# A change to a kernel

A Trainium2 kernel in raw Bass. Each change is traced through the code before it is run; then its result is given, and at the end why.

## The inputs

From the reference program:

~~~python
D_MODEL = 1024
BATCH = 1
SEQ = 256
DEPTH = 2
CHUNK = 64
MIX_WIDTH = D_MODEL
N_MIXERS = 4
GROUP_WIDTH = MIX_WIDTH // N_MIXERS
POOL_WINDOWS = (2, 4, 8, 16)
POOL_GROUP = GROUP_WIDTH // len(POOL_WINDOWS)
SGU_HEADS = 4
SGU_BLOCK = 128
SGU_HEAD_DIM = GROUP_WIDTH // SGU_HEADS
LRU_BLOCKS = 4
LRU_BLOCK_DIM = GROUP_WIDTH // LRU_BLOCKS
CONV_WIDTH = 4
LRU_C = 8.0
HGRN_HEADS = 4
HGRN_HEAD_DIM = GROUP_WIDTH // HGRN_HEADS
N_IN_SLICES = 9
IN_WIDTH = N_IN_SLICES * GROUP_WIDTH
D_FF = 7 * D_MODEL // 2
N_EXPERTS = 8
TOP_K = 2
N_DENSE = (DEPTH + 1) // 2
N_MOE = DEPTH // 2
EPS = 1e-6
MIN_FORGET = 1e-30
kernel_name = 'hybrid_stream_block'
~~~

The reference program's inputs, by name, type and shape:

~~~text
x: float32 [1, 256, 1024]
c: float32 [1, 1024]
w_mod: float32 [2, 1024, 6144]
b_mod: float32 [2, 6144]
norm_mix: float32 [2, 1024]
norm_ffn: float32 [2, 1024]
norm_final: float32 [1024]
w_in: float32 [2, 1024, 2304]
w_out: float32 [2, 1024, 1024]
pool_w: float32 [2, 4, 64, 64]
pool_scale: float32 [2, 256]
pool_out_norm: float32 [2, 256]
sgu_ws: float32 [2, 4, 128, 128]
sgu_b: float32 [2, 4, 128]
sgu_out_norm: float32 [2, 256]
conv_w: float32 [2, 4, 256]
conv_b: float32 [2, 256]
lru_wa: float32 [2, 4, 64, 64]
lru_ba: float32 [2, 256]
lru_wx: float32 [2, 4, 64, 64]
lru_bx: float32 [2, 256]
lru_lambda: float32 [2, 256]
lru_out_norm: float32 [2, 256]
hgrn_gamma: float32 [2, 256]
hgrn_out_norm: float32 [2, 256]
ffn_w1: float32 [1, 1024, 3584]
ffn_w3: float32 [1, 1024, 3584]
ffn_w2: float32 [1, 3584, 1024]
router_w: float32 [1, 1024, 8]
router_b: float32 [1, 8]
moe_w1: float32 [1, 8, 1024, 3584]
moe_w3: float32 [1, 8, 1024, 3584]
moe_w2: float32 [1, 8, 3584, 1024]
~~~

## The kernel

This version passes the check below. Parts that the changes do not touch are left out, as marked.

~~~python
from contextlib import ExitStack
import concourse.bass as bass
from concourse import mybir
P = 128
D = 1024
KB = D // P
T = 256
TT = T // P
DEPTH = 2
G = 256
CB = G // P
HD = 64
# ... lines 13 to 17 left out
W = 512
# ... lines 19 to 24 left out
C = 16
NC = T // C
CT_ = P // C
# ... lines 28 to 45 left out
COLS = {n: i * G for i, n in enumerate(("pa", "pu", "pv", "px", "pg", "dq", "dfz", "di", "dg"))}
GROUPS = ("dfz", "di", "dq", "px", "pg", "pv", "dg", "pu", "pa")
WIN_ORDER = (3, 2, 1, 4, 0)
MOD_PARTS = ("sh1", "sc1", "sh2", "sc2", "g1", "g2")
MOD_COL = {"sh1": 0, "sc1": 1, "g1": 2, "sh2": 3, "sc2": 4, "g2": 5}
# ... lines 51 to 60 left out
QUARTER = {u: m for m, u in enumerate(QUARTERS)}
# ... lines 62 to 64 left out
WIDE = 2 * W
# ... lines 66 to 76 left out
def last_unit(kind, J):
    return max(2 * i + 1 for i, c in enumerate(MOE_ORDER) if c[:2] == (kind, J))
class Steps:
    def __init__(self, sem, names):
        self.sem, self.names = sem, names
        self.count = 0
        self.index = {n: i + 1 for i, n in enumerate(names)}
    def at(self, name, rep=0):
        return rep * len(self.names) + self.index[name]
    def said(self, name):
        assert self.names[self.count % len(self.names)] == name, (self.names[self.count % len(self.names)], name)
        self.count += 1
# ... lines 89 to 96 stand in the diff
        ("params neg abs min gm gd0 gd1 gs gr p0 p1 c1 lb0 lb1 lbo lbn ls lk0 lk1").split(),
    "pre_a":
        ("c gexp lexp lln").split(),
    "pre_t":
        ("c rows").split(),
    "mod_v":
        ("c0k0 c0k1 c0k2 c0k3 c0k4 c0k5 c0k6 c0k7 c1k0 c1k1 c1k2 c1k3 c1k4 c1k5 c1k6 c1k7").split(),
    "first_v":
        ("c0k0 c0k1 c0k2 c0k3 c0k4 c0k5 c1k0 c1k1 c1k2 c1k3 c1k4 c1k5").split(),
    "mod_t":
        ("sum").split(),
    "mod_e":
        ("add fin").split(),
    "gate_t":
        ("sum").split(),
    "gate_v":
        ("g0 g1").split(),
    "norm_v":
        ("rc0 xn0 rc1 xn1 h2 h3 h6 h7").split(),
    "norm_a":
        ("sq0 rt0 sq1 rt1 h0 h1 h4 h5").split(),
# ... lines 118 to 131 stand in the diff
    "tri_e":
        ("e").split(),
    "tri_q":
        ("q").split(),
    "chain_v":
        ("s").split(),
    "res_v":
        ("r0 r1 r2 r3 r4 r5 r6 r7").split(),
    "ffn_v":
# ... lines 141 to 193 left out
def hybrid_stream_block(nc, a, out):
    ctx = ExitStack()
    with ctx:
        def sb(name, shape, dt=F32):
            return ctx.enter_context(nc.sbuf_tensor(name, shape, dt))
        def sem(name):
            return ctx.enter_context(nc.semaphore(name))
# ... lines 201 to 203 left out
        ring_low = sb("ring_low", [P, RING, KB * W], F32R)
        x = sb("x", [P, TT, D])
        shared = ExitStack()
        h_high = shared.enter_context(nc.sbuf_tensor("h_high", [P, KB, T], F32R))
        shared.close()
        xn = sb("xn", [P, TT, D])
        y_t = xn[:, :, :].rearrange("p t (b c) -> p (t b) c", c=T)
        mod_tmp = sb("mod_tmp", [P, KB])
        mod_col = sb("mod_col", [P, DEPTH * 4, KB])
        gate_row = sb("gate_row", [P, D])
        consts = sb("consts", [P, 7, P])
# ... lines 215 to 220 stand in the diff
        params = sb("params", [P, DEPTH, NROWS])
        c_row = sb("c_row", [KB, P])
        c_act = sb("c_act", [P, KB])
        lru_k = sb("lru_k", [P, DEPTH, 2, CB])
        floor_col = sb("floor_col", [P, DEPTH, 3, CB])
        small = sb("small", [P, 16, 8])
        sgu_bias = sb("sgu_bias", [NH, P])
        norm_s = sb("norm_s", [P, 4, TT])
# ... lines 229 to 231 left out
        shared.enter_context(nc.sbuf_tensor("mod_acc_place", [P, 2, D], F32R))
        tmp_r = shared.enter_context(nc.sbuf_tensor("tmp_r", [P, 14, G * CB], F32R))
# ... lines 234 to 237 left out
        tmp = low.enter_context(nc.sbuf_tensor("tmp", [P, 14, G * CB], F32))
        v_wide = low.enter_context(nc.sbuf_tensor("v_wide", [P, 2, W], F32))
        tri = low.enter_context(nc.sbuf_tensor("tri", [P, C, NC, C], F32))
        state = low.enter_context(nc.sbuf_tensor("state", [P, CB, NC, HD], F32))
# ... lines 242 to 246 left out
        s_full = v_wide[:, :, :].rearrange("p t (h n) -> p t h n", h=NH)
        prow = tmp[0:NROWS, 0, 0:DEPTH * P].rearrange("p (l n) -> p l n", l=DEPTH)
        low.close()
        moe_mem = ExitStack()
        def mb(name, shape, dt=F32):
            return moe_mem.enter_context(nc.sbuf_tensor(name, shape, dt))
# ... lines 253 to 274 left out
        bank = [ctx.enter_context(nc.psum_tensor(f"bank{i}", [P, W], F32)) for i in range(8)]
# ... lines 276 to 295 left out
        mix_v, mix_a, mix_t = steps("mix_v"), steps("mix_a"), steps("mix_t")
# ... lines 297 to 309 left out
        def done(eng, ins, s, name, rep=0):
# ... lines 311 to 407 left out
        def _(eng):
            for n, (key, src, _) in enumerate(chunks):
# ... lines 410 to 418 left out
                if key == ("mod", 0, "sc1", 1):
                    eng.dma_start(dst[:, 0:KB // 2, :], src[:, 0:KB // 2, :]).then_inc(s_early, 16)
                    eng.dma_start(dst[:, KB // 2:, :], src[:, KB // 2:, :]).then_inc(landed[n % RING], 16)
                else:
                    eng.dma_start(dst, src).then_inc(landed[n % RING], 16)
            def load_pass(q):
                for c in range(NE * NCH):
# ... lines 426 to 435 left out
                    if kind == "w2":
                        src = we.rearrange("(b p) n -> p b n", p=P)[:, j * W // P:(j + 1) * W // P, :]
                        dst = place.rearrange("p (b n) -> p b n", n=D)
                    else:
                        cols = len(GROUPS_OF[j]) * W
                        k = KB * W // cols
                        src = we.rearrange("(k p) n -> p k n", p=P)[:, half * k:(half + 1) * k, j * WIDE:j * WIDE + cols]
                        dst = place.rearrange("p (k n) -> p k n", n=cols)
                    eng.dma_start(dst, src).then_inc(landed[(NPRE + c) % RING], 16)
# ... lines 445 to 453 left out
        def _(eng):
            def load_blocks(l):
                for k, w in enumerate((a["pool_w"], a["lru_wa"], a["lru_wx"])):
                    for q in range(2):
                        eng.dma_start(blocks[q * HD:(q + 1) * HD, k, :, q * HD:(q + 1) * HD],
# ... lines 459 to 463 left out
            def load_gate(l, part):
                col = MOD_COL[part] * D
                eng.dma_start(gate_row[:, :], a["b_mod"][l:l + 1, col:col + D].to_broadcast([P, D]))\
                   .then_inc(s_gate, 16)
            consts_made = 0
            def made(ins):
                nonlocal consts_made
                consts_made += 1
                ins.then_inc(s_const, 1)
                eng.wait_ge(s_const, consts_made)
            made(eng.memset(consts[:, :, :], 1.0))
            made(eng.affine_select(out=ident, in_=ident, compare_op=ALU.is_equal, fill=0.0, base=0,
                                   pattern=[[-1, P]], channel_multiplier=1))
            made(eng.affine_select(out=triu, in_=triu, compare_op=ALU.is_ge, fill=0.0, base=0,
                                   pattern=[[1, P]], channel_multiplier=-1))
            made(eng.affine_select(out=before, in_=before, compare_op=ALU.is_ge, fill=0.0, base=-1,
                                   pattern=[[1, P]], channel_multiplier=-1))
            made(eng.affine_select(out=head_ones[:, 0:HD], in_=head_ones[:, 0:HD], compare_op=ALU.is_ge, fill=0.0,
                                   base=HD - 1, pattern=[[0, HD]], channel_multiplier=-1))
            made(eng.affine_select(out=head_ones[:, HD:P], in_=head_ones[:, HD:P], compare_op=ALU.is_ge, fill=0.0,
                                   base=-HD, pattern=[[0, HD]], channel_multiplier=1))
            made(eng.iota(iota_f, [[1, P]], base=0, channel_multiplier=0, allow_small_or_imprecise_dtypes=True))
            made(eng.tensor_copy(head_sel[:, 0:1], head_ones[:, 0:1]))
            made(eng.tensor_copy(head_sel[:, 1:2], head_ones[:, HD:HD + 1]))
            made(eng.memset(eps_col[:, :], EPS))
            assert consts_made == FIRST_CONSTS
            made(eng.memset(scan_keep[:, :], 1.0))
            made(eng.memset(scan_keep[:, 0:T:C], 0.0))
            made(eng.memset(chunk_of[:, :], 1.0))
            made(eng.affine_select(out=chunk_of[:, :], in_=chunk_of[:, :], compare_op=ALU.is_ge, fill=0.0, base=0,
# ... lines 494 to 499 stand in the diff
            made(eng.affine_select(out=row_sel[:, :, :], in_=row_sel[:, :, :], compare_op=ALU.is_ge, fill=0.0,
                                   base=0, pattern=[[P, CB], [1, P]], channel_multiplier=-HD))
            made(eng.memset(x_pad[:, :, :], 0.0))
            made(eng.memset(blocks[:, :, :, :], 0.0))
            made(eng.memset(tri[:, :, :, :], 0.0))
            made(eng.memset(state[:, :, 0, :], 0.0))
            assert consts_made == MIX_CONSTS
            arrived(eng, ("mod", 0, "sc1", 1))
# ... lines 508 to 511 left out
            made(eng.memset(band_a[:, :, :], 1.0))
            for g, win in enumerate(WINDOWS):
                made(eng.memset(band_a[:, g, :], 1.0 / win))
                for t in range(win - 1):
                    made(eng.memset(band_a[:, g, t:t + 1], 1.0 / (t + 1)))
                made(eng.memset(band_b[:, g, :], 1.0 / win))
                for m, n in ((band_a[:, g, :], EDGE), (band_b[:, g, :], P)):
                    made(eng.affine_select(out=m, in_=m, compare_op=ALU.is_ge, fill=0.0, base=0,
                                           pattern=[[1, n]], channel_multiplier=-1))
                    made(eng.affine_select(out=m, in_=m, compare_op=ALU.is_ge, fill=0.0, base=win - 1,
                                           pattern=[[-1, n]], channel_multiplier=1))
                    made(eng.tensor_tensor(m[:, 0:P], m[:, 0:P], ident, ALU.subtract))
            assert consts_made == N_CONSTS
# ... lines 525 to 537 left out
            eng.dma_start(gate_row[:, :], a["norm_final"].rearrange("(o d) -> o d", o=1).to_broadcast([P, D]))\
               .then_inc(s_gate, 16)
        @block.tensor
        def _(eng):
            mm = nc.tensor.matmul
            def row_sum_columns(l, part):
# ... lines 544 to 552 left out
                for k in range(KB):
                    ins = mm(b[:, n * KB + k:n * KB + k + 1], mod_acc[:, n % 2, k * P:(k + 1) * P], ones[:, 0:1],
                             start=not more, stop=True, skip_group_check=more)
                mark(ins.then_inc(mod_t.sem, 1), mod_t, "sum")
            def first_columns(n, half):
                key = ("mod", 0, MOD_PARTS[n], half)
                arrived(eng, key)
                for k in range(DVE_K, KB):
                    for i in range(KB // 2):
                        c = n * KB + half * KB // 2 + i
                        mm(mod_bank(0, n)[:, c:c + 1], wide(key)[:, k, i * P:(i + 1) * P], c_act[:, k:k + 1],
                           start=half == 0 and k == DVE_K and i == 0, stop=False, skip_group_check=True)
            def row_sum_wide(l, which, b):
# ... lines 566 to 568 left out
                for half in range(2):
                    ins = mm(b[half][:, :], ones, mod_acc[:, n % 2, half * W:(half + 1) * W], start=True, stop=True)
# ... lines 571 to 583 left out
            def mixers(l):
                free = {"px": (mix_a, "sig"), "pg": (mix_v, "v"), "pv": (mix_a, "q"), "dg": (mix_a, "xp"),
                        "pu": (mix_a, "gate_c"), "pa": (mix_a, "gv1")}
                def project(name):
# ... lines 588 to 594 left out
                    for i in range(2):
                        for k in range(KB):
                            if name == "dfz" and i == 0 and k % 2 == 0:
                                h_made(2 * l, k)
                            if name in ("di", "pv", "pa"):
                                ins = mm(b[:, i * G:(i + 1) * G], h_t[:, k, i * P:(i + 1) * P], w[:, k, off:off + G],
                                         start=k == 0, stop=k == KB - 1)
                            else:
                                ins = mm(b[:, i * T:(i + 1) * T], w[:, k, off + i * P:off + (i + 1) * P], h_t[:, k, :],
                                         start=k == 0, stop=k == KB - 1)
                    mark(ins.then_inc(mix_t.sem, 1), mix_t, name)
                def channel_sum(b, src, name):
                    for i in range(CB):
                        ins = mm(b[:, 0:T], ones, src[:, i * T:(i + 1) * T], start=i == 0, stop=i == CB - 1)
                    mark(ins.then_inc(mix_t.sem, 1), mix_t, name)
                project("dfz")
                eng.wait_ge(s_ws, 32 * (l + 1))
                for h in range(NH):
                    ins = nc.tensor.transpose(bank[3][:, h * P:(h + 1) * P], ws_t[:, h, :], ident)
                mark(ins.then_inc(mix_t.sem, 1), mix_t, "ws")
                project("di")
                project("dq")
                eng.wait_ge(mix_a.sem, mix_a.at("kh", l))
                for tt in range(TT):
                    for i in range(CB):
                        ins = nc.tensor.transpose(bank[4][:, tt * G + i * P:tt * G + (i + 1) * P],
                                                  tmp[:, 4, i * T + tt * P:i * T + (tt + 1) * P], ident)
# ... lines 622 to 633 stand in the diff
                eng.wait_ge(mix_v.sem, mix_v.at("xc1", l))
                eng.wait_ge(s_blk, 96 * (l + 1))
                eng.wait_ge(chain_v.sem, chain_v.at("s", l * CHAIN + CHAIN - 1))
                for k, name in ((1, "wa"), (2, "wx")):
                    for i in range(CB):
                        ins = mm(bank[3 + k][:, i * T:(i + 1) * T], blocks[:, k, i, :], tmp[:, 7, i * T:(i + 1) * T],
                                 start=True, stop=True)
                    mark(ins.then_inc(mix_t.sem, 1), mix_t, name)
                def scores(i):
                    for r in range(C):
                        eng.wait_ge(tri_q.sem, tri_q.at("q", (l * CB + i) * C + r))
                        for tt in range(TT):
                            c0 = (tt * CB + i) * 2 * C
                            ins = mm(bank[6][:, c0 + r:c0 + 2 * C:C],
                                     tri[:, r, tt * CT_:(tt + 1) * CT_, :].rearrange("p i s -> p (i s)"),
# ... lines 649 to 651 left out
                project("dg")
                if l == 0:
                    row_sum_columns(0, "sh2")
                project("pu")
                project("pa")
                scores(1)
                eng.wait_ge(mix_v.sem, mix_v.at("wst", l))
                for tt in range(TT):
                    eng.wait_ge(mix_v.sem, mix_v.at(f"sf{tt}", l))
                    for h in range(NH):
                        q, i = h % 2, h // 2
                        mm(bank[3][q * HD:(q + 1) * HD, i * T + tt * P:i * T + (tt + 1) * P],
                           tmp[:, 6, tt * G + h * HD:tt * G + (h + 1) * HD], s_full[:, tt, h, :],
                           start=tt == 0 and i == 0, stop=False, skip_group_check=True)
                eng.wait_ge(mix_v.sem, mix_v.at("qt", l))
                for h in range(NH):
                    q, i = h % 2, h // 2
                    for c in range(1, NC):
                        ins = mm(bank[3][q * HD:(q + 1) * HD, i * T + c * C:i * T + (c + 1) * C],
                                 state[q * HD:(q + 1) * HD, i, c, :],
                                 tmp[q * HD:(q + 1) * HD, 3, i * T + c * C:i * T + (c + 1) * C],
# ... lines 673 to 675 left out
                eng.wait_ge(mix_v.sem, mix_v.at("wst", l))
                eng.wait_ge(mix_a.sem, mix_a.at("r1", l))
                for tt in range(TT):
                    for i in range(CB):
                        mm(bank[4][:, i * T + tt * P:i * T + (tt + 1) * P], row_sel[:, i, :], sgu_bias[:, :],
                           start=tt == 0 and i == 0, stop=False, skip_group_check=True)
                for tt in range(TT):
                    for h in range(NH):
                        q, i = h % 2, h // 2
                        ins = mm(bank[4][q * HD:(q + 1) * HD, i * T + tt * P:i * T + (tt + 1) * P],
                                 tmp[:, 4, tt * G + h * HD:tt * G + (h + 1) * HD], ws_t[:, h, :],
# ... lines 687 to 694 left out
                mark(mm(bank[7][:, :], head_ones, tmp[:, 2, :], start=True, stop=True).then_inc(mix_t.sem, 1),
                     mix_t, "ssd")
# ... lines 697 to 699 left out
                eng.wait_ge(mix_a.sem, mix_a.at("pa", l))
                eng.wait_ge(mix_v.sem, mix_v.at("sf1", l))
                eng.wait_ge(s_const, N_CONSTS)
# ... lines 703 to 709 left out
                mark(ins.then_inc(mix_t.sem, 1), mix_t, "aband")
# ... lines 711 to 938 left out
            for l in range(DEPTH):
                turn_xn(2 * l)
                if l == 0:
# ... lines 942 to 944 left out
                    mark(ins.then_inc(pre_t.sem, 1), pre_t, "rows")
                    first_columns(1, 1)
                    row_sum_columns(0, "sc1")
                    eng.wait_ge(s_const, MIX_CONSTS)
# ... lines 949 to 960 left out
        def _(eng):
# ... lines 962 to 989 left out
            def mod_columns(l, part):
# ... lines 991 to 996 left out
                if part.startswith("sh"):
                    done(eng, tt_(mod_tmp[:, :], b, bias, ALU.add).then_inc(mod_e.sem, 1), mod_e, "add", rep)
                    done(eng, nc.vector.tensor_copy(mod_col[:, rep, :], mod_tmp[:, :]).then_inc(mod_e.sem, 1),
                         mod_e, "fin", rep)
                else:
                    done(eng, stt(out=mod_tmp[:, :], in0=b, scalar=1.0, in1=bias, op0=ALU.add, op1=ALU.add).then_inc(mod_e.sem, 1),
# ... lines 1003 to 1005 left out
            def gate(l, which, b):
# ... lines 1007 to 1009 left out
                for half in range(2):
                    g = gate_row[:, half * W:(half + 1) * W]
                    done(eng, tt_(g, b[half][:, :], g, ALU.add).then_inc(gate_v.sem, 1), gate_v, f"g{half}", rep)
# ... lines 1013 to 1019 left out
            def norm_h(q):
                for b in (1, 3):
                    eng.wait_ge(norm_t.sem, norm_t.at(f"t{b}", q))
                    for i in range(2):
                        k = 2 * b + i
                        done(eng, ts_(h_t[:, k, :], bank[4 + b][:, i * T:(i + 1) * T],
                                      mod_col[:, 2 * q + 1, k:k + 1], mod_col[:, 2 * q, k:k + 1], ALU.mult, ALU.add).then_inc(norm_v.sem, 1),
                             norm_v, f"h{k}", q)
            def residual(rep, src, waits):
                t = h_t[:, 0:2, :].rearrange("p k t -> p (k t)") if rep < 3 else act_s[:, 0, :]
                for n in range(4):
# ... lines 1031 to 1033 left out
                    c = slice(half * W, (half + 1) * W)
                    done(eng, tt_(t, src[n], gate_row[:, c], ALU.mult).then_inc(res_v.sem, 1),
                         res_v, f"r{2 * n}", rep)
                    done(eng, tt_(x[:, tt, c], x[:, tt, c], t, ALU.add).then_inc(res_v.sem, 1),
                         res_v, f"r{2 * n + 1}", rep)
            def mixers(l):
                def v(ins, name):
                    done(eng, ins, mix_v, name, l)
                def t(i):
                    return tmp[:, i, :]
                eng.wait_ge(mix_t.sem, mix_t.at("ws", l))
                v(tt_(ws_t[:, :, :], bank[3][:, :].rearrange("p (h n) -> p h n", h=NH),
                      triu.unsqueeze(1).to_broadcast([P, NH, P]), ALU.mult).then_inc(mix_v.sem, 1), "wst")
                eng.wait_ge(mix_a.sem, mix_a.at("sig", l))
                for i in range(CB):
                    c = slice(i * T, (i + 1) * T)
                    v(ts_(t(1)[:, c], t(0)[:, c], floor_col[:, l, 1, i:i + 1], floor_col[:, l, 0, i:i + 1],
                          ALU.mult, ALU.add).then_inc(mix_v.sem, 1), f"f{i}")
                for i in range(CB):
                    c = slice(i * T, (i + 1) * T)
                    v(ts_(t(2)[:, c], t(0)[:, c], floor_col[:, l, 2, i:i + 1], floor_col[:, l, 1, i:i + 1],
                          ALU.mult, ALU.add).then_inc(mix_v.sem, 1), f"k{i}")
                v(ts_(t(3), t(1), LN_FLOOR, None, ALU.max).then_inc(mix_v.sem, 1), "fa")
                v(ts_(t(4), t(1), MIN_FORGET, LN_FLOOR, ALU.max, ALU.min).then_inc(mix_v.sem, 1), "fb")
                v(ts_(t(2), t(2), LN_FLOOR, None, ALU.max).then_inc(mix_v.sem, 1), "kc")
                eng.wait_ge(mix_a.sem, mix_a.at("lnb", l))
                v(tt_(t(3), t(3), t(4), ALU.add).then_inc(mix_v.sem, 1), "lf")
                for i in range(CB):
                    c = slice(i * T, (i + 1) * T)
                    v(nc.vector.tensor_tensor_scan(t(1)[:, c], scan_keep[:, :], t(3)[:, c], 0.0, ALU.mult, ALU.add).then_inc(mix_v.sem, 1),
                      f"b{i}")
                eng.wait_ge(mix_a.sem, mix_a.at("lnk", l))
                v(tt_(t(2), t(1), t(2), ALU.subtract).then_inc(mix_v.sem, 1), "bk")
                b4 = t(1).rearrange("p (n s) -> p n s", s=C)
                bk4 = t(2).rearrange("p (n s) -> p n s", s=C)
                v(tt_(t(4).rearrange("p (n s) -> p n s", s=C), b4[:, :, C - 1:C].to_broadcast([P, CB * NC, C]), bk4,
                      ALU.subtract).then_inc(mix_v.sem, 1), "kd")
                def differences(i):
                    for r in range(C):
# ... lines 1073 to 1078 left out
                        n = slice(i * NC, (i + 1) * NC)
                        done(eng, tt_(tri[:, r, :, 0:r + 1], b4[:, n, r:r + 1].to_broadcast([P, NC, r + 1]),
                                      bk4[:, n, 0:r + 1], ALU.subtract).then_inc(tri_d.sem, 1), tri_d, "d", rep)
                def times_q(i):
                    q4 = t(0).rearrange("p (n s) -> p n s", s=C)
                    for r in range(C):
                        rep = (l * CB + i) * C + r
                        eng.wait_ge(tri_e.sem, tri_e.at("e", rep))
                        n = slice(i * NC, (i + 1) * NC)
                        done(eng, tt_(tri[:, r, :, 0:r + 1], tri[:, r, :, 0:r + 1],
# ... lines 1089 to 1102 stand in the diff
                differences(0)
                values_by_chunk(0)
# ... lines 1105 to 1111 stand in the diff
                    c = slice(i * T, (i + 1) * T)
                    v(ts_(t(7)[:, c], x_pad[:, i, 0:T], par("conv_w", l, i), par("conv_b", l, i), ALU.mult, ALU.add).then_inc(mix_v.sem, 1),
                      f"cv{i}0")
                    for k in range(1, CONV):
                        v(stt(out=t(7)[:, c], in0=x_pad[:, i, k:k + T], scalar=par("conv_w", l, k * CB + i),
# ... lines 1117 to 1129 stand in the diff
                v(tt_(t(3), t(3), t(0), ALU.mult).then_inc(mix_v.sem, 1), "qt")
                if l == 0:
                    mod_part(0, 2)
                differences(1)
                times_q(1)
                if l == 0:
                    mod_columns(0, "sh2")
                eng.wait_ge(mix_a.sem, mix_a.at("a1", l))
                v(tt_(t(11), t(10), t(10), ALU.mult).then_inc(mix_v.sem, 1), "a2")
                eng.wait_ge(mix_a.sem, mix_a.at("th1", l))
                v(stt(out=t(11), in0=t(11), scalar=1.0, in1=t(8), op0=ALU.add, op1=ALU.mult).then_inc(mix_v.sem, 1),
                  "m")
                v(ts_(t(11), t(11), 0.0, None, ALU.max).then_inc(mix_v.sem, 1), "m0")
                v(tt_(t(9), t(9), t(7), ALU.mult).then_inc(mix_v.sem, 1), "ix")
                eng.wait_ge(mix_a.sem, mix_a.at("sm", l))
                v(tt_(t(9), t(11), t(9), ALU.mult).then_inc(mix_v.sem, 1), "bb")
                for i in range(CB):
                    c = slice(i * T, (i + 1) * T)
                    v(nc.vector.tensor_tensor_scan(t(8)[:, c], t(10)[:, c], t(9)[:, c], 0.0, ALU.mult, ALU.add).then_inc(mix_v.sem, 1),
                      f"hs{i}")
# ... lines 1150 to 1156 stand in the diff
                    v(tt_(s_full[:, tt, :, :].rearrange("p h (j r) -> p h j r", r=C),
                          sc.unsqueeze(2).to_broadcast([P, NH, CT_, C]),
                          chunk_of[:, :].unsqueeze(1).unsqueeze(3).to_broadcast([P, NH, CT_, C]), ALU.mult).then_inc(mix_v.sem, 1),
                      f"sf{tt}")
                eng.wait_ge(mix_a.sem, mix_a.at("gv1", l))
                v(ts_(small[:, 1, 0:2], small[:, 0, 0:2], -1.0 / G, None, ALU.mult).then_inc(mix_v.sem, 1), "mu")
                for tt in range(TT):
                    c = slice(tt * G, (tt + 1) * G)
                    v(ts_(t(4)[:, c], t(4)[:, c], small[:, 1, tt:tt + 1], None, ALU.add).then_inc(mix_v.sem, 1),
# ... lines 1166 to 1168 left out
                for tt in range(TT):
                    c = slice(tt * G, (tt + 1) * G)
# ... lines 1171 to 1181 left out
                for i in range(CB):
                    c = slice(i * T, (i + 1) * T)
                    v(stt(out=y_t[:, 6 + i, :], in0=t(2)[:, c], scalar=par("hgrn_out", l, i), in1=t(13)[:, c],
                          op0=ALU.mult, op1=ALU.mult).then_inc(mix_v.sem, 1), f"yd{i}")
                for n, (name, at, rt, src, par_name) in enumerate((("c", 4, 9, 12, "lru_out"), ("b", 2, 10, 7, "sgu_out"),
# ... lines 1187 to 1190 left out
                    for i in range(CB):
                        c = slice(i * T, (i + 1) * T)
                        v(stt(out=y_t[:, at + i, :], in0=t(src)[:, c], scalar=par(par_name, l, i), in1=r,
                              op0=ALU.mult, op1=ALU.mult).then_inc(mix_v.sem, 1), f"y{name}{i}")
            def mod_step(n, step):
# ... lines 1196 to 1205 left out
                for k in range(first, first + 2):
                    if k == 0:
                        ins = ts_(dst, wide(key)[:, 0, :], c_act[:, 0:1], None, ALU.mult)
                    else:
                        ins = stt(out=dst, in0=wide(key)[:, k, :], scalar=c_act[:, k:k + 1], in1=dst,
                                  op0=ALU.mult, op1=ALU.add)
# ... lines 1212 to 1216 left out
            def ffn():
                for half in range(2):
                    k = slice(half * KB // 2, (half + 1) * KB // 2)
# ... lines 1220 to 1222 left out
                for m, (kind, j, hb) in enumerate(QUARTERS):
                    if m >= HIGHS:
                        quarter_rest(m)
                    if m >= 2 and QUARTERS[m - 2][0] == "w3" and QUARTERS[m - 2][2] % 2 == 1:
# ... lines 1227 to 1232 left out
                        done(eng, tt_(tmp[:, 2 + 2 * (jj % 2) + i, :], tmp[:, i, :], bank[2 + i][:, :], ALU.mult).then_inc(ffn_v.sem, 1),
# ... lines 1234 to 1249 left out
            def routing():
# ... lines 1251 to 1255 left out
                m1, f1, m2, d, r, er = (route_c[:, i, :, :] for i in range(6))
# ... lines 1257 to 1261 left out
                for n, (src, m, s) in enumerate(((lg, m1, sel1), (lg2, m2, sel2))):
                    done_(nc.vector.tensor_reduce(m, src, X, ALU.max).then_inc(route_v.sem, 1), f"max{n}")
                    done_(tt_(eq, src, wide_(m), ALU.is_equal).then_inc(route_v.sem, 1), f"eq{n}")
                    done_(stt(out=cand, in0=eq, scalar=-100.0, in1=ids, op0=ALU.mult, op1=ALU.add).then_inc(route_v.sem, 1),
                          f"cand{n}")
                    done_(nc.vector.tensor_reduce(f1, cand, X, ALU.min).then_inc(route_v.sem, 1), f"first{n}")
                    done_(tt_(s, cand, wide_(f1), ALU.is_equal).then_inc(route_v.sem, 1), f"pick{n}")
                    if n == 0:
                        done_(stt(out=lg2, in0=s, scalar=-3e38, in1=lg, op0=ALU.mult, op1=ALU.add).then_inc(route_v.sem, 1),
                              "lg2")
                done_(tt_(sel, sel1, sel2, ALU.add).then_inc(route_v.sem, 1), "sel")
# ... lines 1273 to 1281 left out
                done_(ts_(r, er, 1.0, None, ALU.add).then_inc(route_v.sem, 1), "one")
# ... lines 1283 to 1286 left out
                done_(tt_(wt, wt, w, ALU.add).then_inc(route_v.sem, 1), "wt")
# ... lines 1288 to 1304 left out
            def dispatch_again(e, u, rep):
                src = chosen[:, :, e, :] if isinstance(e, int) else \
                    chosen[:, :, bass.ds(e, 1), :].rearrange("p c o t -> p c (o t)")
                done(eng, nc.vector.tensor_copy(choice[:, u, :, :], src).then_inc(choice_v.sem, 1), choice_v, "c", rep - NE)
# ... lines 1309 to 1386 left out
            def experts(q):
                if q:
                    done(eng, ts_(chosen[:, 0, 0:NE, :], chosen[:, 0, 0:NE, :], float(-SLOTS), None, ALU.add).then_inc(slot_v.sem, 1),
# ... lines 1390 to 1410 left out
            eng.wait_ge(pre_t.sem, pre_t.at("rows"))
# ... lines 1412 to 1414 left out
            pv = lambda ins, name: done(eng, ins, pre_v, name)
# ... lines 1416 to 1421 left out
            pv(ts_(sm(0), lam, -1.0, None, ALU.mult).then_inc(pre_v.sem, 1), "neg")
            pv(tt_(sm(1), sm(0), lam, ALU.max).then_inc(pre_v.sem, 1), "abs")
            pv(ts_(sm(2), lam, 0.0, None, ALU.min).then_inc(pre_v.sem, 1), "min")
            r = ROWS["gamma"][0]
            g0, g1 = params[:, 0, r:r + CB], params[:, 0, r + CB:r + 2 * CB]
            pv(tt_(small[:, 3, 0:CB], g0, g1, ALU.max).then_inc(pre_v.sem, 1), "gm")
            pv(tt_(small[:, 4, 0:CB], g0, small[:, 3, 0:CB], ALU.subtract).then_inc(pre_v.sem, 1), "gd0")
            pv(tt_(small[:, 4, CB:2 * CB], g1, small[:, 3, 0:CB], ALU.subtract).then_inc(pre_v.sem, 1), "gd1")
            eng.wait_ge(pre_a.sem, pre_a.at("gexp"))
            e0, e1 = small[:, 5, 0:CB], small[:, 5, CB:2 * CB]
            pv(tt_(small[:, 3, 0:CB], e0, e1, ALU.add).then_inc(pre_v.sem, 1), "gs")
            pv(nc.vector.reciprocal(small[:, 3, 0:CB], small[:, 3, 0:CB]).then_inc(pre_v.sem, 1), "gr")
            pv(tt_(e0, e0, small[:, 3, 0:CB], ALU.mult).then_inc(pre_v.sem, 1), "p0")
            pv(tt_(e1, e1, small[:, 3, 0:CB], ALU.mult).then_inc(pre_v.sem, 1), "p1")
            pv(tt_(e1, e0, e1, ALU.add).then_inc(pre_v.sem, 1), "c1")
            pv(tt_(floor_col[:, 0, 0, :], e0, e0, ALU.subtract).then_inc(pre_v.sem, 1), "lb0")
            pv(tt_(floor_col[:, 1, 0, :], e1, e0, ALU.subtract).then_inc(pre_v.sem, 1), "lb1")
            pv(ts_(floor_col[:, :, 1, :], floor_col[:, :, 0, :], -1.0, 1.0, ALU.mult, ALU.add).then_inc(pre_v.sem, 1),
               "lbo")
            pv(ts_(floor_col[:, :, 2, :], floor_col[:, :, 0, :], 1.0, -1.0, ALU.mult, ALU.add).then_inc(pre_v.sem, 1),
               "lbn")
            eng.wait_ge(pre_a.sem, pre_a.at("lln"))
            pv(tt_(sm(2), sm(2), sm(7), ALU.subtract).then_inc(pre_v.sem, 1), "ls")
            pv(ts_(lru_k[:, :, 0, :], sm(2), LRU_C, None, ALU.mult).then_inc(pre_v.sem, 1), "lk0")
            pv(ts_(lru_k[:, :, 1, :], sm(2), -LRU_C, None, ALU.mult).then_inc(pre_v.sem, 1), "lk1")
            eng.wait_ge(s_const, MIX_CONSTS)
# ... lines 1448 to 1476 left out
        def _(eng):
# ... lines 1478 to 1500 left out
            def mixers(l):
                def s(ins, name):
                    done(eng, ins, mix_a, name, l)
                def t(i):
                    return tmp[:, i, :]
                eng.wait_ge(mix_t.sem, mix_t.at("dfz", l))
                s(act(t(0), bank[0][:, :], ACT.Sigmoid).then_inc(mix_a.sem, 1), "sig")
                eng.wait_ge(mix_v.sem, mix_v.at("fa", l))
                s(act(t(3), t(3), ACT.Ln).then_inc(mix_a.sem, 1), "lna")
                eng.wait_ge(mix_v.sem, mix_v.at("fb", l))
                s(act(t(4), t(4), ACT.Ln, scale=1.0 / LN_FLOOR).then_inc(mix_a.sem, 1), "lnb")
                eng.wait_ge(mix_v.sem, mix_v.at("kc", l))
                s(act(t(2), t(2), ACT.Ln).then_inc(mix_a.sem, 1), "lnk")
                eng.wait_ge(mix_v.sem, mix_v.at("b1", l))
# ... lines 1515 to 1517 left out
                eng.wait_ge(mix_v.sem, mix_v.at("kd", l))
# ... lines 1519 to 1526 left out
                eng.wait_ge(mix_t.sem, mix_t.at("dq", l))
                s(act(t(0), bank[2][:, :], ACT.Silu).then_inc(mix_a.sem, 1), "q")
                eng.wait_ge(mix_t.sem, mix_t.at("kt", l))
                s(act(t(5), bank[4][:, :], ACT.Copy).then_inc(mix_a.sem, 1), "kt")
                eng.wait_ge(mix_t.sem, mix_t.at("px", l))
# ... lines 1532 to 1534 left out
                eng.wait_ge(mix_t.sem, mix_t.at("pg", l))
                s(act(t(12), bank[1][:, :], ACT.Gelu_apprx_tanh).then_inc(mix_a.sem, 1), "gate_c")
                eng.wait_ge(mix_t.sem, mix_t.at("pv", l))
# ... lines 1538 to 1542 left out
                for name, b, dst, bias in (("r", 4, 8, "lru_ba"), ("i", 5, 9, "lru_bx")):
                    eng.wait_ge(mix_t.sem, mix_t.at("wa" if name == "r" else "wx", l))
# ... lines 1545 to 1558 left out
                eng.wait_ge(mix_t.sem, mix_t.at("dg", l))
# ... lines 1560 to 1567 left out
                s(act(small[:, 3, 0:2], small[:, 2, 0:2], ACT.Sqrt, bias=eps_col[:, 0:1], scale=1.0 / G).then_inc(mix_a.sem, 1),
                  "rv")
                eng.wait_ge(mix_t.sem, mix_t.at("pu", l))
                s(act(t(7), bank[1][:, :], ACT.Gelu_apprx_tanh).then_inc(mix_a.sem, 1), "gu")
                eng.wait_ge(mix_t.sem, mix_t.at("pa", l))
                s(act(t(11), bank[2][:, :], ACT.Copy).then_inc(mix_a.sem, 1), "pa")
                eng.wait_ge(mix_t.sem, mix_t.at("o", l))
                s(act(t(2), bank[3][:, :], ACT.Square).then_inc(mix_a.sem, 1), "sqd")
                eng.wait_ge(mix_t.sem, mix_t.at("ssd", l))
                s(act(t(5), bank[7][:, :], ACT.Sqrt, bias=eps_col[:, 0:1], scale=1.0 / HD).then_inc(mix_a.sem, 1),
                  "rtd")
                eng.wait_ge(mix_t.sem, mix_t.at("ssc", l))
                s(act(t(9)[:, 0:T], bank[5][:, 0:T], ACT.Sqrt, bias=eps_col[:, 0:1], scale=1.0 / G).then_inc(mix_a.sem, 1),
                  "rtc")
                eng.wait_ge(mix_t.sem, mix_t.at("aband", l))
# ... lines 1583 to 1585 left out
                eng.wait_ge(mix_t.sem, mix_t.at("ssb", l))
                s(act(t(10)[:, 0:T], bank[7][:, 0:T], ACT.Sqrt, bias=eps_col[:, 0:1], scale=1.0 / G).then_inc(mix_a.sem, 1),
# ... lines 1588 to 1597 left out
                s(act(t(2)[:, 0:T], bank[5][:, 0:T], ACT.Sqrt, bias=eps_col[:, 0:1], scale=1.0 / G).then_inc(mix_a.sem, 1),
# ... lines 1599 to 1604 left out
            def ffn():
# ... lines 1606 to 1610 left out
                for m, (kind, j, hb) in enumerate(QUARTERS):
# ... lines 1612 to 1614 left out
                    if m >= HIGHS and QUARTERS[m - HIGHS][0] == "w1" and QUARTERS[m - HIGHS][2] % 2 == 1:
# ... lines 1616 to 1619 left out
                        done(eng, act(tmp[:, i, :], bank[i][:, :], ACT.Silu).then_inc(ffn_a.sem, 1),
# ... lines 1621 to 1625 left out
            def at_highs(j):
# ... lines 1627 to 1630 left out
                done(eng, act(gated_high(j), tmp[:, a0:a0 + 2, :], ACT.Copy).then_inc(part_a.sem, 1),
# ... lines 1632 to 1738 left out
            for name, src in (("norm_mix", a["norm_mix"]), ("norm_ffn", a["norm_ffn"]),
# ... lines 1740 to 1744 left out
                eng.dma_start(prow[r:r + k, :, :], src.rearrange("l (r p) -> r l p", p=P)).then_inc(s_rows, 16)
# ... lines 1746 to 1757 left out
            eng.wait_ge(s_const, MIX_CONSTS)
# ... lines 1759 to 1800 left out
~~~

## The check

Each version is built for the chip and then run in the instruction-level simulator with its race detector on. The run must end, and the outputs must be finite and agree with the reference within bounds. A version can fail by a data race, a semaphore race, a deadlock, NaN or inf, wrong values, a read of memory that it has not written, or a refusal by the build. The simulator fills memory that was never written with NaN and refuses most reads of bytes that still belong to an earlier tile. The race detector takes semaphore waits and drains, with what follows from them, as order. Queue order serves between TensorE's matmuls and transposes, except in the row-tile case below; on another engine it does not order a compute instruction's write after an earlier compute instruction's read, whatever the distance. It also counts as data races, when nothing orders them, two engines on one PSUM bank and 32-partition quadrant, reads included; two matmuls from different row tiles of one tiling mode into one bank and quadrant; and two Pool instructions in which different Q7 cores both read or both write the same 16 partitions, the cores being counted from each operand's start partition. A wait on an engine's compute instruction covers its earlier compute instructions. Most reads of SBUF or PSUM bytes last written under another tensor's name are refused, padding included.

## Change 1, to the kernel above

~~~diff
--- before.py
+++ after.py
@@ -89,8 +89,8 @@
 N_ROW_LOADS = 17
 FIRST_CONSTS = 10
 DVE_K = 6
-MIX_CONSTS = 22
-N_CONSTS = 81
+MIX_CONSTS = 23
+N_CONSTS = 82
 CHAIN = CB * (NC - 1)
 STEPS = {
     "pre_v":
@@ -118,14 +118,14 @@
     "norm_t":
         ("t0 t1 t2 t3").split(),
     "mix_v":
-        ("wst f0 f1 k0 k1 fa fb kc lf b0 b1 bk kd v vx0 vx1 vx2 vx3 vx4 vx5 vx6 vx7 cv00 cv01 cv02 xc0 "
+        ("wst f0 f1 k0 k1 fa fb kc lf b0 b1 bk kd v vx0 vx1 vx2 vx3 cv00 cv01 cv02 xc0 "
          "cv10 cv11 cv12 xc1 qt a2 m m0 ix bb hs0 hs1 yc_raw sf0 sf1 mu vc0 vc1 rvr vn0 vn1 yb_raw rec_d "
          "od yd0 yd1 rec_c yc0 yc1 rec_b yb0 yb1 rec_a ya0 ya1").split(),
     "mix_a":
         ("sig lna lnb lnk eb ea kh q kt xp gate_c gv0 gv1 r0 r1 i0 i1 a0 a1 th0 th1 sm gate_d sqc sv0 sv1 "
          "rv gu pa sqd rtd rtc pd sqb rtb ps0 ps1 sqa rta").split(),
     "mix_t":
-        ("dfz ws di dq kt px u0 u1 u2 u3 u4 u5 u6 u7 pg pv wa wx sc0 dg pu pa sc1 o z ssd ssc aband ssb "
+        ("dfz ws di dq kt px u0 u1 u2 u3 pg pv wa wx sc0 dg pu pa sc1 o z ssd ssc aband ssb "
          "apool ssa wout0 wout1 wout2 wout3").split(),
     "tri_d":
         ("d").split(),
@@ -215,6 +215,7 @@
         ident, ones, head_ones, triu, lower, before, iota_f = (consts[:, i, :] for i in range(7))
         scan_keep = sb("scan_keep", [P, T])
         chunk_of = sb("chunk_of", [P, CT_])
+        half_chunk = sb("half_chunk", [P, CT_ // 2])
         head_sel = sb("head_sel", [P, 2])
         row_sel = sb("row_sel", [NH, CB, P])
         eps_col = sb("eps_col", [P, 1])
@@ -494,6 +495,7 @@
                                    pattern=[[-C, CT_]], channel_multiplier=1))
             made(eng.affine_select(out=chunk_of[:, :], in_=chunk_of[:, :], compare_op=ALU.is_ge, fill=0.0,
                                    base=C - 1, pattern=[[C, CT_]], channel_multiplier=-1))
+            made(eng.tensor_tensor(half_chunk[:, :], chunk_of[:, 0:CT_ // 2], chunk_of[:, CT_ // 2:], ALU.add))
             made(eng.memset(row_sel[:, :, :], 1.0))
             made(eng.affine_select(out=row_sel[:, :, :], in_=row_sel[:, :, :], compare_op=ALU.is_ge, fill=0.0,
                                    base=HD - 1, pattern=[[-P, CB], [-1, P]], channel_multiplier=HD))
@@ -622,12 +624,17 @@
                 mark(ins.then_inc(mix_t.sem, 1), mix_t, "kt")
                 project("px")
                 eng.wait_ge(mix_a.sem, mix_a.at("kt", l))
-                for n, (i, tt, q) in enumerate((i, tt, q) for i in range(CB) for tt in range(TT) for q in range(2)):
-                    h = 2 * i + q
+                for n, (i, tt) in enumerate((i, tt) for i in range(CB) for tt in range(TT)):
                     eng.wait_ge(mix_v.sem, mix_v.at(f"vx{n}", l))
-                    b = bank[6 + tt] if i == 0 else bank[4 + tt]
-                    ins = mm(b[q * HD:(q + 1) * HD, :], tmp[:, 5, tt * G + h * HD:tt * G + (h + 1) * HD],
-                             v_wide[:, n % 2, :], start=True, stop=True)
+                    v2 = v_wide[:, n % 2, :].rearrange("p (j c) -> p j c", c=2 * HD)
+                    for q in range(2):
+                        h = 2 * i + q
+                        for rows in range(2):
+                            r = slice(rows * HD, (rows + 1) * HD)
+                            b = bank[(6 if i == 0 else 4) + rows]
+                            o = b[q * HD:(q + 1) * HD, tt * T:(tt + 1) * T].rearrange("p (j c) -> p j c", c=HD)
+                            ins = mm(o, tmp[r, 5, tt * G + h * HD:tt * G + (h + 1) * HD],
+                                     v2[r, :, q * HD:(q + 1) * HD], start=True, stop=True)
                     mark(ins.then_inc(mix_t.sem, 1), mix_t, f"u{n}")
                 project("pg")
                 project("pv")
@@ -1089,14 +1096,13 @@
                                       q4[:, n, r:r + 1].to_broadcast([P, NC, r + 1]), ALU.mult).then_inc(tri_q.sem, 1),
                              tri_q, "q", rep)
                 def values_by_chunk(n):
-                    i, tt, q = n // (2 * TT), n // 2 % TT, n % 2
-                    h = 2 * i + q
+                    i, tt = n // TT, n % TT
                     if n >= 2:
                         eng.wait_ge(mix_t.sem, mix_t.at(f"u{n - 2}", l))
-                    src = t(6)[:, tt * G + h * HD:tt * G + (h + 1) * HD]
-                    v(tt_(v_wide[:, n % 2, :].rearrange("p (j c) -> p j c", j=CT_),
-                          src.unsqueeze(1).to_broadcast([P, CT_, HD]),
-                          chunk_of[:, :].unsqueeze(2).to_broadcast([P, CT_, HD]), ALU.mult).then_inc(mix_v.sem, 1),
+                    src = t(6)[:, tt * G + i * P:tt * G + (i + 1) * P]
+                    v(tt_(v_wide[:, n % 2, :].rearrange("p (j c) -> p j c", c=P),
+                          src.unsqueeze(1).to_broadcast([P, CT_ // 2, P]),
+                          half_chunk[:, :].unsqueeze(2).to_broadcast([P, CT_ // 2, P]), ALU.mult).then_inc(mix_v.sem, 1),
                       f"vx{n}")
                 eng.wait_ge(mix_t.sem, mix_t.at("di", l))
                 v(nc.vector.tensor_copy(t(6), bank[1][:, :]).then_inc(mix_v.sem, 1), "v")
@@ -1105,7 +1111,7 @@
                 values_by_chunk(1)
                 eng.wait_ge(mix_a.sem, mix_a.at("q", l))
                 times_q(0)
-                for n in range(2, 8):
+                for n in range(2, 4):
                     values_by_chunk(n)
                 eng.wait_ge(mix_a.sem, mix_a.at("xp", l))
                 for i in range(CB):
@@ -1117,13 +1123,14 @@
                               in1=t(7)[:, c], op0=ALU.mult, op1=ALU.add).then_inc(mix_v.sem, 1),
                           f"cv{i}{k}" if k < CONV - 1 else f"xc{i}")
                 eng.wait_ge(mix_a.sem, mix_a.at("ea", l))
-                eng.wait_ge(mix_t.sem, mix_t.at("u7", l))
+                eng.wait_ge(mix_t.sem, mix_t.at("u3", l))
                 if l:
                     eng.wait_ge(mix_t.sem, mix_t.at("o", l - 1))
                 ea = small[:, 8:12, :].rearrange("p a b -> p (a b)")
                 for c in range(NC - 1):
                     for i in range(CB):
-                        u = bank[(6 if i == 0 else 4) + c // CT_][:, (c % CT_) * HD:(c % CT_ + 1) * HD]
+                        at = c // CT_ * T + c % (CT_ // 2) * HD
+                        u = bank[(6 if i == 0 else 4) + c % CT_ // (CT_ // 2)][:, at:at + HD]
                         done(eng, stt(out=state[:, i, c + 1, :], in0=state[:, i, c, :],
                                       scalar=ea[:, i * NC + c:i * NC + c + 1], in1=u, op0=ALU.mult, op1=ALU.add).then_inc(chain_v.sem, 1),
                              chain_v, "s", l * CHAIN + c * CB + i)
@@ -1150,7 +1157,7 @@
                 v(tt_(t(12), t(12), t(8), ALU.mult).then_inc(mix_v.sem, 1), "yc_raw")
                 if l == 0:
                     mod_part(0, 3)
-                eng.wait_ge(mix_t.sem, mix_t.at("u7", l))
+                eng.wait_ge(mix_t.sem, mix_t.at("u3", l))
                 eng.wait_ge(mix_t.sem, mix_t.at("sc1", l))
                 for tt in range(TT):
                     sc = bank[6][:, tt * NH * C:(tt + 1) * NH * C].rearrange("p (h r) -> p h r", r=C)
~~~

### Trace

1. The diff, hunk by hunk.
- Constants: `MIX_CONSTS` 22 to 23, `N_CONSTS` 81 to 82; both are waited on through `s_const`.
- Step lists: `vx4..vx7` leave `mix_v`, `u4..u7` leave `mix_t`.
- New SBUF tensor `half_chunk`, [128, 4] fp32.
- Pool: a new `tensor_tensor` writes `half_chunk` from two halves of `chunk_of`.
- TensorE: four trips (i, tt), each with four matmuls of K = 64 over (q, rows), into `bank[6 + rows]` or `bank[4 + rows]`, columns `tt*T:(tt+1)*T`.
- VectorE `values_by_chunk`: source 128 columns wide, mask `half_chunk`, output `v_wide[:, n % 2, :]` as [128, 4, 128].
- The loop becomes `range(2, 4)`.
- Chain: waits on `u3`, new bank and column index for `u`.
- Before `sf`: waits on `u3`.

2. Constant counts. The ten `made` calls up to `FIRST_CONSTS` are followed by `scan_keep` (2), `chunk_of` (3), the new one (1), `row_sel` (3), and `x_pad`, `blocks`, `tri`, `state` (4). That gives 10 + 13 = 23. The later block is unchanged, so 81 + 1 = 82. The asserts hold.

3. `half_chunk` on Pool. Is `chunk_of` finished when it is read? `made` does `ins.then_inc(s_const, 1)` then `eng.wait_ge(s_const, consts_made)`, so each Pool instruction waits for the completion of the previous one. All operands are SBUF fp32 and start at partition 0. `chunk_of[p, j]` is 1 where `16j <= p <= 16j + 15`, so `half_chunk[p, j]` is 1 where `p // 16` is j or j + 4. VectorE runs `eng.wait_ge(s_const, MIX_CONSTS)` at the end of its preamble, before the mixers, and 23 covers the new write, which is number 16. `half_chunk` holds 16 bytes per partition.

4. Step names. VectorE marks `vx0`, `vx1`, then `vx2`, `vx3`; TensorE marks `u0..u3` once per trip. Both match the lists. Is there a wait cycle? `vx0` and `vx1` wait on no `u`. `u0` needs `vx0` and `kt`; `vx2` needs `u0`, `vx3` needs `u1`. The chain waits for `u3`, which needs only `vx3`. No cycle forms.

5. `v_wide` slots. `vx2` overwrites slot 0 after `eng.wait_ge(mix_t.sem, mix_t.at(f"u{n - 2}", l))`. The mark `u0` sits on the last of the four matmuls. The Trainium skill, in "TensorE: Matmul & The Clock Gate", states that matmuls start and end in program order, tiled ones included, so one increment on the last covers all four. `s_full` aliases `v_wide` and is written after the wait on `u3`.

6. Values. For trip (i, tt), `v2[p, j, q*64 + d]` is `v[p, head 2i+q, d]` times `half_chunk[p, j]`. With `rows = 0`, partitions 0..63 hold chunks 0..3, so block j is chunk j; with `rows = 1`, block j is chunk j + 4. The output holds 4 × 64 = 256 columns at `tt*256`. The chain reads:
- c = 0: bank +0, at 0.
- c = 5: `5 % 8 // 4 = 1`, at 0 + 64; tile 0, chunk 5, block 1.
- c = 9: bank +0, at 256 + 64; tile 1, chunk 1.
- c = 14: `6 // 4 = 1`, at 256 + 128; tile 1, chunk 6, block 2.
All agree with the writes. Every matmul has `start=True, stop=True`, so clearing the written-bits of the bank loses nothing; the data of tt = 0 stays when tt = 1 is written.

7. Operand legality. `lhsT` is [64, 64] and `rhs` is [64, 4, 64], both starting at partition 0 or 64. The output starts at partition 0 or 64 and lies in one bank. The tile positions are (0 or 64, 0 or 64), matching the operand starts.

8. Row tiles among the new matmuls. The order per trip:
- (q0, rows0): row tile 0, bank 6, partitions 0..63.
- (q0, rows1): row tile 64, bank 7, partitions 0..63.
- (q1, rows0): row tile 0, bank 6, partitions 64..127.
- (q1, rows1): row tile 64, bank 7, partitions 64..127.
Trip 1 repeats this at columns 256..511; trips 2 and 3 use banks 4 and 5. Banks 6 and 4 see only row tile 0, banks 7 and 5 only row tile 64. No bank and quadrant receives two row tiles of this mode, so the rule on one tiling mode is met by `+ rows`.

9. Bank 4 against ScalarE. Trip 2 now writes bank 4, which ScalarE read at `act(t(5), bank[4][:, :], ACT.Copy)`. The line `eng.wait_ge(mix_a.sem, mix_a.at("kt", l))` precedes all trips and orders it, along with the transposes into bank 4 and the write of `tmp[:, 5]`. It also covers all earlier ScalarE reads, including those of banks 5 and 7 in the previous layer (`rtc`, `rta`, `rtd`, `rtb`).

10. Earlier full-array matmuls into the same banks. Bank 5 was written by `ssc` and probably `ssa`, bank 7 by `ssd` and `ssb`; ScalarE waited on those marks and its later `kt` is waited on by TensorE. Banks 4..7 are also read by VectorE in `norm_h` after waits on `norm_t`, and `vx{n}` follows those reads on VectorE through `done`. The body of `done` and the banks of `wout` are left out. The wait on `vx{n}` covers earlier VectorE instructions, such as `gate` and `residual`.

11. Later matmuls into the same banks. `wa` and `wx` write banks 4 and 5 with K = 128 after `eng.wait_ge(chain_v.sem, chain_v.at("s", l * CHAIN + CHAIN - 1))`. The chain itself waited on `u3`, so the new writes and the chain's reads are both ordered before them. `scores` into bank 6 and `ssd` into bank 7 come later on the same queue, behind that wait. `project("pg")` follows directly; ScalarE reads it from bank 1, which the new matmuls never touch. The bank of `pv` is chosen in lines left out; its wait in `free` is unchanged, and the set of banks 4..7 in use is the same as before.

12. Reads across row tiles. Both row tiles read different partitions of `tmp[:, 5]` and `v_wide`; these reads do not conflict. `tmp[:, 5]` is next written at `sv0`, after a wait on `vc1`, which follows the chain's wait on `u3`.

13. Removed waits. The waits on `vx4..vx7` and `u2..u5` go with the removed trips. The remaining waits on `u0`, `u1`, `u3` protect the same slots, and the chain still starts after the last matmul.

14. Weighing. Counts, step names, masks and indices agree, and each bank receives one row tile only. The riskiest new access is the pair of 64-row matmuls writing the same PSUM quadrants back to back; `b = bank[(6 if i == 0 else 4) + rows]` separates them by bank, and the waits on `kt`, `vx{n}` and the chain separate them from full-array writes. The version is expected to pass.

Verdict before the run: it passes the check (chance of passing: 80 in 100).

### Result

The version passed the check.

## Why change 1 passed

A near version failed with a data race:

~~~text
PsumBankConflict: PSUM bank conflict (core 0): PE WRITE(bank6) and the earlier PE WRITE(bank6) both use PSUM bank 6, partitions 0-31, and nothing orders them: the earlier instruction is PE instruction #140 and engine PE is only synchronized with PE instructions through #123. PSUM collision: two Tensor Engine matmuls from different row tiles (stationary operands at SBUF partitions 0 and 64, tiling mode 64x64) write the same PSUM bank quadrant (partitions 0-63 and 0-63) without ordering. The PE array runs different row tiles of one tiling mode concurrently; on trn2 this is NRT error 1004 (PSUM_COLLISION) at 4 or more fp32 columns per matmul and silently wrong sums at 1-2 columns.
[cut]
~~~

From that version to this one:

~~~diff
--- before.py
+++ after.py
@@ -627,5 +627,4 @@
                 for n, (i, tt) in enumerate((i, tt) for i in range(CB) for tt in range(TT)):
                     eng.wait_ge(mix_v.sem, mix_v.at(f"vx{n}", l))
-                    b = bank[6 + tt] if i == 0 else bank[4 + tt]
                     v2 = v_wide[:, n % 2, :].rearrange("p (j c) -> p j c", c=2 * HD)
                     for q in range(2):
@@ -633,5 +632,6 @@
                         for rows in range(2):
                             r = slice(rows * HD, (rows + 1) * HD)
-                            o = b[q * HD:(q + 1) * HD, rows * T:(rows + 1) * T].rearrange("p (j c) -> p j c", c=HD)
+                            b = bank[(6 if i == 0 else 4) + rows]
+                            o = b[q * HD:(q + 1) * HD, tt * T:(tt + 1) * T].rearrange("p (j c) -> p j c", c=HD)
                             ins = mm(o, tmp[r, 5, tt * G + h * HD:tt * G + (h + 1) * HD],
                                      v2[r, :, q * HD:(q + 1) * HD], start=True, stop=True)
@@ -1130,5 +1130,6 @@
                 for c in range(NC - 1):
                     for i in range(CB):
-                        u = bank[(6 if i == 0 else 4) + c // CT_][:, (c % CT_) * HD:(c % CT_ + 1) * HD]
+                        at = c // CT_ * T + c % (CT_ // 2) * HD
+                        u = bank[(6 if i == 0 else 4) + c % CT_ // (CT_ // 2)][:, at:at + HD]
                         done(eng, stt(out=state[:, i, c + 1, :], in0=state[:, i, c, :],
                                       scalar=ea[:, i * NC + c:i * NC + c + 1], in1=u, op0=ALU.mult, op1=ALU.add).then_inc(chain_v.sem, 1),
~~~

The weak place is the pair of K = 64 matmuls over `rows`. Their stationary operands start at SBUF partitions 0 and 64, and for one q both write the same PSUM partitions back to back with no wait between them.

The rule comes from the Trainium skill, "PSUM — Partial Sum Buffer": different row tiles cannot access one bank at the same time, and disjoint columns do not help. The message states it for one PSUM bank quadrant and for different row tiles of one tiling mode.

The near version chose `b = bank[6 + tt] if i == 0 else bank[4 + tt]` and separated the row tiles only by columns, `rows * T:(rows + 1) * T`. For i = 0, tt = 0, q = 0, both wrote bank 6, partitions 0-63, which matches the message's bank, partitions and 64x64 mode. That is likely the pair behind #140. The same bank line stood in the passing kernel, where each matmul spanned all 128 rows, so no second row tile existed.

Here `b = bank[(6 if i == 0 else 4) + rows]` gives row tile 0 banks 6 and 4, and row tile 64 banks 7 and 5. The chain's `at` index follows that layout: c = 14, i = 0 reads bank 7 at column 256 + 128 = 384. A run on the chip: not run.

The trace in hindsight. Step 8 decided it: "No bank and quadrant receives two row tiles of this mode", the exact fault of the near version. One sentence of step 10 is false: `norm_h` on VectorE runs `for b in (1, 3)` over `bank[4 + b]`, so it reads banks 5 and 7, not banks 4..7. The list `norm_a` holds `h0 h1 h4 h5`, so ScalarE likely reads banks 4 and 6 there, in lines left out; the wait on `kt` covers such earlier ScalarE reads, and the conclusion stands.

Steps 10 and 11 rested on left-out lines: the body of `done`, the banks of `wout`, `ssa`, `ssb` and `pv`. Step 9 assumed the bank that `rtb` and `rta` read from partly printed lines, and the 81 of step 2 came from the passing assert. The pass settles these for the race detector: it reported no unordered pair. It settles nothing about the chip.

To carry over. When a 128-row matmul is split into 64-row matmuls starting at partitions 0 and 64, list the bank and quadrant each row tile writes. They must differ, or a semaphore wait or an explicit drain must separate them; different columns of one bank and TensorE queue order do not suffice.
